# A change to a kernel

A Trainium2 kernel in Tile for eight cores. Each change is traced through the code before it is run; then its result is given, and at the end why.

## The inputs

From the reference program:

~~~python
D_MODEL = 1024
BATCH = 1
SEQ = 256
DEPTH = 1
MOBA_HEADS = 8
MOBA_HEAD_DIM = 64
MOBA_BLOCK = 256
MOBA_TOPK = 3
MOBA_Q_CHUNK = 64
DIFF_HEADS = 4
DIFF_HEAD_DIM = 64
ATTN_Q_BLOCK = 128
ROPE_THETA = 10000.0
N_GROUPS = 4
EXPERTS_PER_GROUP = 8
N_EXPERTS = N_GROUPS * EXPERTS_PER_GROUP
EXPERT_TOPK = 2
D_EXPERT = 512
NORM_EPS = 1e-6
NEG_INF = -1e30
MOBA_WIDTH = MOBA_HEADS * MOBA_HEAD_DIM
DIFF_QK_WIDTH = DIFF_HEADS * 2 * DIFF_HEAD_DIM
DIFF_V_WIDTH = DIFF_HEADS * 2 * DIFF_HEAD_DIM
_SEGMENTS = (MOBA_WIDTH, MOBA_WIDTH, MOBA_WIDTH, DIFF_QK_WIDTH, DIFF_QK_WIDTH, DIFF_V_WIDTH, D_MODEL, D_MODEL)
IN_WIDTH = sum(_SEGMENTS)
IN_SPLITS = tuple(int(s) for s in np.cumsum(_SEGMENTS)[:-1])
kernel_name = 'hybrid_moba_diffattn_hmoe_adaln'
_drawn_inputs = setup_float32
def setup_float32(seed: int = 0) -> dict:
    key = jax.random.key(0)
    ks = jax.random.split(key, 24)
    D = D_MODEL
    def nrm(k, shape, scale):
        return jax.random.normal(k, shape, jnp.float32) * scale
    return {
        'x': nrm(ks[0], (BATCH, SEQ, D), 1.0),
        'c': nrm(ks[1], (BATCH, D), 1.0),
        'w_ada': nrm(ks[2], (DEPTH, D, 6 * D), 0.5 * D ** -0.5),
        'b_ada': nrm(ks[3], (DEPTH, 6 * D), 0.02),
        'norm1_g': 1.0 + nrm(ks[4], (DEPTH, D), 0.02),
        'w_in': nrm(ks[5], (DEPTH, D, IN_WIDTH), D ** -0.5),
        'lambda_q1': nrm(ks[6], (DEPTH, DIFF_HEAD_DIM), 0.1),
        'lambda_k1': nrm(ks[7], (DEPTH, DIFF_HEAD_DIM), 0.1),
        'lambda_q2': nrm(ks[8], (DEPTH, DIFF_HEAD_DIM), 0.1),
        'lambda_k2': nrm(ks[9], (DEPTH, DIFF_HEAD_DIM), 0.1),
        'diff_subln_g': 1.0 + nrm(ks[10], (DEPTH, 2 * DIFF_HEAD_DIM), 0.02),
        'w_proj_moba': nrm(ks[11], (DEPTH, MOBA_WIDTH, D), MOBA_WIDTH ** -0.5),
        'w_proj_diff': nrm(ks[12], (DEPTH, DIFF_V_WIDTH, D), DIFF_V_WIDTH ** -0.5),
        'w_out': nrm(ks[13], (DEPTH, D, D), D ** -0.5),
        'norm2_g': 1.0 + nrm(ks[14], (DEPTH, D), 0.02),
        'w_group': nrm(ks[15], (DEPTH, D, N_GROUPS), D ** -0.5),
        'b_group': nrm(ks[16], (DEPTH, N_GROUPS), 0.01),
        'w_expert': nrm(ks[17], (DEPTH, D, N_EXPERTS), D ** -0.5),
        'b_expert': nrm(ks[18], (DEPTH, N_EXPERTS), 0.01),
        'w_gate': nrm(ks[19], (DEPTH, N_EXPERTS, D, D_EXPERT), D ** -0.5),
        'w_up': nrm(ks[20], (DEPTH, N_EXPERTS, D, D_EXPERT), D ** -0.5),
        'w_down': nrm(ks[21], (DEPTH, N_EXPERTS, D_EXPERT, D), D_EXPERT ** -0.5),
        'final_g': 1.0 + nrm(ks[22], (D,), 0.02),
    }
def setup_float32(seed=0):
    import zlib
    import numpy as np
    out = dict(_drawn_inputs(seed))
    spreads = {}
    factors = {'b_ada': 2.98,
     'norm1_g': 7.835,
     'lambda_q1': 64.0,
     'lambda_k1': 5.392,
     'lambda_q2': 4.232,
     'lambda_k2': 8.0,
     'diff_subln_g': 8.0,
     'norm2_g': 5.443,
     'b_group': 8.0,
     'b_expert': 8.0,
     'final_g': 8.065}
    for name, (base, spread) in spreads.items():
        noise = np.random.default_rng([zlib.crc32(name.encode()), seed]).standard_normal(out[name].shape)
        drawn = base * np.exp(spread * noise) if base else spread * noise
        out[name] = jnp.asarray(drawn.astype(out[name].dtype))
    for name, factor in factors.items():
        out[name] = (out[name] * factor).astype(out[name].dtype)
    return out
def setup_inputs():
    return {k: jnp.asarray(v).astype(jnp.bfloat16) for k, v in setup_float32(0).items()}
~~~

## The kernel

This version passes the check below. Parts that the changes do not touch are left out, as marked.

~~~python
import numpy as np
from concourse import mybir, bass
from concourse.masks import make_identity, make_causal_mask, make_upper_triangular
AX = ("core_a", "core_b", "hbm")
GROUPS = [list(range(8))]
f32 = mybir.dt.float32
f16 = mybir.dt.float16
bf = mybir.dt.bfloat16
ALU = mybir.AluOpType
ACTF = mybir.ActivationFunctionType
XAX = mybir.AxisListType.X
def input_shard_spec():
    return {
        "w_ada": (None, AX, None),
        "c": (None, AX),
        "w_gate": (None, AX, None, None),
        "w_up": (None, AX, None, None),
        "w_down": (None, AX, None, None),
    }
def bc(ap, axis, n):
    a = ap.unsqueeze(axis)
    shape = list(a.shape)
    shape[axis] = n
    return a.broadcast_to(shape)
def rope_consts():
    inv = 1.0 / (10000.0 ** (np.arange(0, 64, 2, dtype=np.float32) / 64))
    ang = np.arange(256, dtype=np.float32)[None, :] * inv[:, None].astype(np.float32)
    cos, sin = np.cos(ang), np.sin(ang)
    return np.stack([cos, sin], 1).astype(np.float32)
def kernel(tc, ins, outs):
    nc = tc.nc
    V, A, G, PE, SP = nc.vector, nc.scalar, nc.gpsimd, nc.tensor, nc.sync
    out = outs[0]
    def mm(o, l, r, s, e):
        return nc.tensor.matmul(o, l, r, start=s, stop=e)
    def exchange(pairs, **kw):
        with tc.collective(replica_groups=GROUPS, shared_outs=[d[:] for d, _ in pairs], sems=len(pairs)) as cc:
            incs = [cc.remote_dma_broadcast_einops(d[:], s[:], remote_sem=cc.sems[i], **kw) for i, (d, s) in enumerate(pairs)]
            for i, (d, s) in enumerate(pairs):
                cc.wait_inc(cc.sems[i], incs[i], acquire=[d[:]])
    with tc.sbuf_pool(name="sbo", bufs=1) as sbo, tc.sbuf_pool(name="sb", bufs=1) as sb, tc.psum_pool(name="ps", bufs=1) as ps:
        _n = [0]
        KB = 1024
        CAP, TOP = 64, 256
        place = {
            "wp": 0, "xg": 0, "ysp0": 4 * KB,  "ysp4": 6 * KB, "ysp6": 7 * KB, "yrp0": 8 * KB, "yrp4": 10 * KB, "yrp6": 11 * KB, "hid": 12 * KB, "fs": 14 * KB,
            "wo": 16 * KB, "ye0": 16 * KB, "ye1": 18 * KB, "sg": 20 * KB, "fo": 24 * KB, "Sg": 28 * KB, "Sw": 29 * KB, "SwT": 30 * KB,
            "hh": 32 * KB, "hl": 36 * KB, "mg": 32 * KB, "x2": 34 * KB, "h2": 35 * KB, "h2h": 36 * KB, "hs0": 37 * KB, "hs1": 38 * KB,
            "ada": 40 * KB, "weu3": 40 * KB, "H0": 48 * KB, "H1": 50 * KB,
            "xs": 53 * KB, "hf": 53 * KB, "weg3": 53 * KB,
            "wi": 61 * KB, "wed3": 61 * KB,
        }
        def T(shape, dt, name):
            _n[0] += 1
            if name in place:
                return sbo.tile(shape, dt, name=f"{name}_{_n[0]}", tag=f"{name}_{_n[0]}", offset=place[name])
            return sb.tile(shape, dt, name=f"{name}_{_n[0]}", tag=f"{name}_{_n[0]}")
        def P(tag, shape, dt=f32):
            _n[0] += 1
            return ps.tile(shape, dt, name=f"p{tag}_{_n[0]}", tag=tag)
        def after(x, *ys):
            for y in ys:
                tc.add_manual_dep(x.ins, y.ins.name, mybir.DependencyInfo(mybir.DependencyClass.NoSync, mybir.DependencyReason.DATA), reason="order")
# ... lines 64 to 66 left out
        V.memset(eps[:], 1e-6)
        def rsqrt(o, i, scale):
            A.activation(o, i, ACTF.Ln, scale=scale, bias=eps[:])
            A.activation(o, o, ACTF.Exp, scale=-0.5)
        chain = []
        def load(o, i, back=None):
            d = SP.dma_start(out=o, in_=i)
            if back:
                if len(chain) >= back:
                    tc.add_manual_dep(d.ins, chain[-back].ins.name, mybir.DependencyInfo(mybir.DependencyClass.Sync, mybir.DependencyReason.DATA), reason="pace")
                chain.append(d)
            return d
        win = ins["w_in"]
        crow = T([1, 128], bf, "crow")
        load(crow[:], ins["c"][:, :])
        ada = T([128, 6144], bf, "ada")
        load(ada[:, 0:2048], ins["w_ada"][0, :, 0:2048])
        xt = T([128, 2, 1024], bf, "xt")
        load(xt[:], ins["x"][0].rearrange("(a p) d -> p a d", p=128))
        vra = T([24, 128], bf, "vra")
        load(vra[0:16, :], ins["b_ada"][0, 0:2048].rearrange("(r p) -> r p", p=128))
        load(vra[16:24, :], ins["norm1_g"][0].rearrange("(r p) -> r p", p=128))
        ropes = T([32, 2, 256], f32, "ropes")
        load(ropes[:], nc.inline_tensor(rope_consts(), name="rope_tab")[:, :, :])
        wi = T([128, 8, 7, 64], bf, "wi")
        for j0, j1 in ((0, 4), (4, 8)):
            rows = win[0, 128 * j0:128 * j1, :].rearrange("(k p) c -> p k c", p=128)
            for i, sg_ in enumerate((0, 3, 1, 4, 2)):
                load(wi[:, j0:j1, i, :], rows[:, :, bass.ds(pid * 64 + 512 * sg_, 64)])
            load(wi[:, j0:j1, 5:7, :].rearrange("p k a c -> p k (a c)"), rows[:, :, bass.ds((pid // 2) * 128 + 2560, 128)])
        load(ada[:, 2048:4096], ins["w_ada"][0, :, 2048:4096], 3)
        vrb = T([57, 128], bf, "vrb")
        load(vrb[0:32, :], ins["b_ada"][0, 2048:6144].rearrange("(r p) -> r p", p=128))
        load(ada[:, 4096:6144], ins["w_ada"][0, :, 4096:6144], 3)
        load(vrb[32:40, :], ins["norm2_g"][0].rearrange("(r p) -> r p", p=128))
        load(vrb[40:41, :], ins["diff_subln_g"][:, :])
        wgt = T([128, 8, 256], bf, "wgt")
        load(wgt[:], win[0, :, bass.ds(pid * 256 + 3072, 256)].rearrange("(k p) c -> p k c", p=128), 3)
        lams = T([1, 4, 64], bf, "lams")
        xo = T([32, 1024], bf, "xo")
        rb = T([1, 36], bf, "rb")
        wrb = T([128, 8, 36], bf, "wrb")
        fgb = T([128, 2, 128], bf, "fgb")
        small = [(lams[:, i, :], ins[n][:, :]) for i, n in enumerate(("lambda_q1", "lambda_k1", "lambda_q2", "lambda_k2"))]
        small += [(xo[:], ins["x"][0, bass.ds(pid * 32, 32), :]), (rb[:, 0:4], ins["b_group"][:, :]), (rb[:, 4:36], ins["b_expert"][:, :])]
        small += [(wrb[:, :, 0:4], ins["w_group"][0].rearrange("(k p) c -> p k c", p=128)), (wrb[:, :, 4:36], ins["w_expert"][0].rearrange("(k p) c -> p k c", p=128))]
        small += [(fgb[32 * c:32 * c + 32], ins["final_g"][:].rearrange("(h c f) -> c h f", h=2, c=4)[c].partition_broadcast(32)) for c in range(4)]
        wp = T([128, 8, 1024], bf, "wp")
        wo = T([128, 8, 1024], bf, "wo")
        for h in range(16):
            n = ("w_proj_moba", "w_proj_diff", "w_out", "w_out")[h // 4]
            load((wp if h < 8 else wo)[:, h % 8, :], ins[n][0, 128 * (h % (8 if h >= 8 else 4)):128 * (h % (8 if h >= 8 else 4)) + 128], 4)
            if h < len(small):
                load(*small[h])
        weg, weu, wed = [], [], []
        def load_gu(e):
            weg.append(T([128, 8, 512], bf, f"weg{e}"))
            weu.append(T([128, 8, 512], bf, f"weu{e}"))
            for w, n in ((weg, "w_gate"), (weu, "w_up")):
                for h in range(4):
                    load(w[e][:, 2 * h:2 * h + 2, :], ins[n][0, e, 256 * h:256 * h + 256].rearrange("(k p) c -> p k c", p=128), 4)
        def load_down(e0):
            for e in (e0, e0 + 1):
                wed.append(T([128, 4, 1024], bf, f"wed{e}"))
            for h in range(2):
                for k in range(2):
                    for e in (e0, e0 + 1):
                        if e0 and h:
                            c = slice(512 + 256 * k, 768 + 256 * k)
                            load(wed[e][:, :, c], ins["w_down"][0, e, :, c].rearrange("(k p) c -> p k c", p=128), 4)
                        else:
                            load(wed[e][:, 2 * k:2 * k + 2, 512 * h:512 * h + 512], ins["w_down"][0, e, 256 * k:256 * k + 256, 512 * h:512 * h + 512].rearrange("(k p) c -> p k c", p=128), 4)
        load_gu(0)
        load_gu(1)
        load_down(0)
        load_gu(2)
        ident = T([128, 128], f32, "ident")
        make_identity(nc, ident[:])
        identb = T([128, 128], bf, "identb")
        G.tensor_copy(identb[:], ident[:])
        ones = T([128, 128], f32, "ones")
        G.memset(ones[:], 1.0)
        onesb = T([128, 1], bf, "onesb")
        G.memset(onesb[:], 1.0)
        cmask = T([128, 384], bf, "cmask")
        G.memset(cmask[:], 0.0)
        make_causal_mask(nc, cmask[:, 0:128], mask_val=-1e30)
        G.tensor_copy(cmask[:, 256:384], cmask[:, 0:128])
        identh = T([128, 128], f16, "identh")
        G.tensor_copy(identh[:], ident[:])
        ustr = T([128, 128], bf, "ustr")
        make_upper_triangular(nc, ustr[:], val=1.0, diag=False)
        uinc = T([128, 128], bf, "uinc")
        make_upper_triangular(nc, uinc[:], val=1.0, diag=True)
        iota_i = T([128, 64], mybir.dt.int32, "iota_i")
        G.iota(iota_i[:], pattern=[[1, 64]], base=1, channel_multiplier=0)
        iota = T([128, 64], f32, "iota")
        G.tensor_copy(iota[:], iota_i[:])
        qsum = T([128, 4, 32], f32, "qsum")
        V.tensor_reduce(qsum[:, 0, :], ident[:].rearrange("p (i t) -> p t i", i=4), XAX, ALU.add)
        for i in range(1, 4):
            G.tensor_copy(qsum[:, i, :], qsum[:, 0, :])
        perm = T([128, 128], f32, "perm")
        G.tensor_copy(perm[:].rearrange("p (h a c) -> p h a c", h=2, a=2)[:, :, 0, :], ident[:].rearrange("p (h a c) -> p h a c", h=2, a=2)[:, :, 1, :])
        G.tensor_copy(perm[:].rearrange("p (h a c) -> p h a c", h=2, a=2)[:, :, 1, :], ident[:].rearrange("p (h a c) -> p h a c", h=2, a=2)[:, :, 0, :])
        zerob = T([128, 512], bf, "zerob")
        G.memset(zerob[:], 0.0)
        rope = T([128, 2, 256], f32, "rope")
        for g in range(4):
            if g % 2:
                G.tensor_copy(rope[32 * g:32 * g + 32], ropes[:])
            else:
                G.tensor_copy(rope[32 * g:32 * g + 32, 0, :], ropes[:, 0, :])
                G.tensor_scalar(rope[32 * g:32 * g + 32, 1, :], ropes[:, 1, :], -1.0, None, ALU.mult)
        pcc = P("a", [128, 1], bf)
        nc.tensor.transpose(pcc[:], crow[:], identb[0:1, 0:1])
        cc_ = T([128, 1], f32, "cc_")
        V.tensor_copy(cc_[:], pcc[:])
        cc_ = cc_[:]
        ce = T([128, 1], f32, "ce")
        cexp = A.activation(ce[:], cc_, ACTF.Exp, scale=-1.0)
        V.tensor_scalar(ce[:], ce[:], 1.0, None, ALU.add)
        V.reciprocal(ce[:], ce[:])
        V.tensor_tensor(ce[:], ce[:], cc_, ALU.mult)
        chl = T([128, 2], f16, "chl")
        V.tensor_copy(chl[:, 0:1], ce[:])
        chl_done = V.tensor_tensor(chl[:, 1:2], ce[:], chl[:, 0:1], ALU.subtract)
        pwm = P("d", [128, 512])
        def warm(n, *prev):
            w = None
            for i in range(n):
                w2 = mm(pwm[:, 0:128], identb[:], identb[:], True, True)
                if w is None and prev:
                    after(w2, *prev)
                w = w2
            return w
        w1 = warm(14)
        def mods_part(c0, n, tag):
            pm = P(tag, [128, n, 2])
            for j in range(n):
                last = mm(pm[:, j, :], ada[:, 128 * (c0 + j):128 * (c0 + j) + 128], chl[:], True, True)
            s = T([128, n], f32, "mods")
            red = V.tensor_reduce(s[:], pm[:], XAX, ALU.add)
            g = T([128, 8, n], f32, "modg")
            exchange([(g, s)], repeat="R P F -> S P R F")
            return g, last, red
        def mods_sum(g, n, bias):
            m = T([128, n], f32, "modm")
            V.tensor_reduce(m[:], g[:].rearrange("p r c -> p c r"), XAX, ALU.add)
            V.tensor_tensor(m[:], m[:], bias, ALU.add)
            return m
        mg1, ml1, mr1 = mods_part(0, 16, "b")
        w2 = warm(40, ml1)
        pva = P("c", [128, 24], bf)
        after(nc.tensor.transpose(pva[:], vra[:], identb[0:24, 0:24]), w2)
        vca = T([128, 24], f32, "vca")
        vcopy = V.tensor_copy(vca[:], pva[:])
        ssq = T([128, 2], f32, "ssq")
        xs = T([128, 2, 1024], f32, "xs")
        xsT = [P(t, [128, 2, 256]) for t in "efgh"]
        after(A.activation(xs[:, 0, :], xt[:, 0, :], ACTF.Square, accum_out=ssq[:, 0:1]), cexp)
        after(V.scalar_tensor_tensor(xs[:, 1, :], xt[:, 1, :], 1.0, xt[:, 1, :], ALU.mult, ALU.mult, accum_out=ssq[:, 1:2]), mr1)
        r1 = T([128, 2], f32, "r1")
        rsqrt(r1[:], ssq[:], 1.0 / 1024)
        A.activation(xs[:, 0, :], xt[:, 0, :], ACTF.Copy, scale=r1[:, 0:1])
        after(vcopy, V.tensor_scalar(xs[:, 1, :], xt[:, 1, :], r1[:, 1:2], None, ALU.mult))
        for j in range(8):
            for a in range(2):
                nc.tensor.transpose(xsT[j // 2][:, j % 2, 128 * a:128 * a + 128], xs[:, a, 128 * j:128 * j + 128], ident[:])
        m1 = mods_sum(mg1, 16, vca[:, 0:16])
        sh1 = m1[:, 0:8]
        A1 = T([128, 8], f32, "A1")
        V.scalar_tensor_tensor(A1[:], m1[:, 8:16], 1.0, vca[:, 16:24], ALU.add, ALU.mult)
        hh = T([128, 8, 256], f16, "hh")
        hl = T([128, 8, 256], f16, "hl")
        hf = T([128, 8, 256], f32, "hf")
        QA, KA, V0, V1 = P("a", [128, 256]), P("b", [128, 256]), P("c", [128, 192]), P("d", [128, 192])
        for j in range(8):
            src = xsT[j // 2][:, j % 2, :]
            A.activation(hf[:, j, :], src, ACTF.Identity, bias=sh1[:, j:j + 1], scale=A1[:, j:j + 1])
            V.tensor_copy(hh[:, j, :], hf[:, j, :])
            (G if j % 3 == 2 else V).tensor_tensor(hl[:, j, :], hf[:, j, :], hh[:, j, :], ALU.subtract)
            for i, hx in enumerate((hh, hl)):
                s, e = (j == 0 and i == 0), (j == 7 and i == 1)
                mm(QA[:], wi[:, j, 0:2, :].rearrange("p a c -> p (a c)"), hx[:, j, :], s, e)
                mm(KA[:], wi[:, j, 2:4, :].rearrange("p a c -> p (a c)"), hx[:, j, :], s, e)
                wv = wi[:, j, 4:7, :].rearrange("p a c -> p (a c)")
                mm(V0[:], hx[:, j, 0:128], wv, s, e)
                qkv = mm(V1[:], hx[:, j, 128:256], wv, s, e)
        pg = [P("e", [128, 256]), None]
        def gates(j, ks, prev):
            for k in ks:
                for i, hx in enumerate((hh, hl)):
                    last = mm(pg[j][:], wgt[:, k, 128 * j:128 * j + 128], hx[:, k, :], k == 0 and i == 0, k == 7 and i == 1)
                    if k == ks[0] and i == 0:
                        after(last, prev)
            return last
        Q, K, Qs, Ks, tq, tk = [T([128, 256], f32, n) for n in ("Q", "K", "Qs", "Ks", "tq", "tk")]
        prot = P("g", [128, 2, 256])
        A.copy(Qs[:], QA[:])
        A.copy(Ks[:], KA[:])
        mm(prot[:, 0, :], perm[:], Qs[:], True, True)
        lastrot = mm(prot[:, 1, :], perm[:], Ks[:], True, True)
        V.tensor_tensor(Q[:], QA[:], rope[:, 0, :], ALU.mult)
        V.tensor_tensor(K[:], KA[:], rope[:, 0, :], ALU.mult)
        V.tensor_tensor(tq[:], prot[:, 0, :], rope[:, 1, :], ALU.mult)
        V.tensor_tensor(tk[:], prot[:, 1, :], rope[:, 1, :], ALU.mult)
        V.tensor_tensor(Q[:], Q[:], tq[:], ALU.add)
        V.tensor_tensor(K[:], K[:], tk[:], ALU.add)
        gates(0, range(8), lastrot)
        vs = [T([128, 256], f32, "vs") for _ in range(2)]
        for a, v in ((0, V0), (1, V1)):
            A.copy(vs[a][:, 0:64], v[:, 0:64])
            A.copy(vs[a][:, 64:256], v[:, 0:192])
        oT = []
        S_ = [P("a", [128, 384]), P("b", [128, 384])]
        for h in range(2):
            mm(S_[h][:], identb[:], cmask[:], True, False)
        for h in range(2):
            b0 = 64 * h
            S = S_[h]
            mm(S[:, 0:128], Q[b0:b0 + 64, 0:128], K[b0:b0 + 64, 0:128], False, False)
            smm = mm(S[:, 128:384], Q[b0:b0 + 64, 128:256], K[b0:b0 + 64, :], False, True)
        pvb = P("c", [128, 41], bf)
        after(nc.tensor.transpose(pvb[:], vrb[0:41, :], identb[0:41, 0:41]), smm)
        vcb = T([128, 41], f32, "vcb")
        V.tensor_copy(vcb[:], pvb[:])
        mg2, ml2, _ = mods_part(16, 32, "d")
        pg[1] = P("f", [128, 256])
        gates(1, range(5), ml2)
        PT_ = [P("c", [128, 384]), P("d", [128, 384])]
        for h in range(2):
            S = S_[h]
            mx = T([128, 2], f32, "mx")
            V.tensor_reduce(mx[:, 0:1], S[:, 0:128], XAX, ALU.max)
            V.tensor_reduce(mx[:, 1:2], S[:, 128:384], XAX, ALU.max)
            V.tensor_scalar(mx[:], mx[:], -0.125, None, ALU.mult)
            pr = T([128, 384], f32, "pr")
            sm = T([128, 2], f32, "sm")
            A.activation(pr[:, 0:128], S[:, 0:128], ACTF.Exp, bias=mx[:, 0:1], scale=0.125, accum_out=sm[:, 0:1])
            A.activation(pr[:, 128:384], S[:, 128:384], ACTF.Exp, bias=mx[:, 1:2], scale=0.125, accum_out=sm[:, 1:2])
            V.reciprocal(sm[:], sm[:])
            dg = T([128, 2, 128], f32, "dg")
            for a in range(2):
                dgl = V.tensor_scalar(dg[:, a, :], ident[:], sm[:, a:a + 1], None, ALU.mult)
            PT = PT_[h]
            for i in range(3):
                mm(PT[:, 128 * i:128 * i + 128], pr[:, 128 * i:128 * i + 128], dg[:, min(i, 1), :], True, True)
            pt = T([128, 384], f32, "pt")
            ptl = (A.copy if h else V.tensor_copy)(pt[:], PT[:])
            O = P("ab"[h], [128, 256])
            vsl = slice(128 * h, 128 * h + 128)
            mm(O[:, 0:128], vs[0][:, vsl], pt[:, 0:128], True, True)
            mm(O[:, 128:256], vs[0][:, vsl], pt[:, 128:256], True, False)
            oml = mm(O[:, 128:256], vs[1][:, vsl], pt[:, 256:384], False, True)
            o = T([128, 8, 32], f32, "o")
            ocp = A.copy(o[:], O[:].rearrange("p (s t) -> p s t", s=8))
            oT.append(o)
        load_gu(3)
        load_down(2)
        gates(1, range(5, 8), oml)
        m2 = mods_sum(mg2, 32, vcb[:, 0:32])
        g1, sh2, sc2, g2 = [m2[:, 8 * i:8 * i + 8] for i in range(4)]
        A2 = T([128, 8], f32, "A2")
        V.scalar_tensor_tensor(A2[:], sc2, 1.0, vcb[:, 32:40], ALU.add, ALU.mult)
        wr = T([128, 8, 36], f32, "wr")
        G.tensor_copy(wr[:], wrb[:])
        rb32 = T([1, 36], f32, "rb32")
        G.tensor_copy(rb32[:], rb[:])
        sh2b = T([128, 8, 32], f32, "sh2b")
        V.tensor_copy(sh2b[:], bc(sh2, 2, 32))
        pbias = P("e", [32, 36])
        mm(pbias[:], ones[0:1, 0:32], rb32[:], True, False)
        for j in range(8):
            mm(pbias[:], sh2b[:, j, :], wr[:, j, :], False, j == 7)
        biasr = T([32, 36], f32, "biasr")
        V.tensor_copy(biasr[:], pbias[:])
        gs = T([128, 8, 2, 32], f32, "gs")
        for j in range(2):
            A.activation(gs[:, :, j, :], pg[j][:].rearrange("p (s t) -> p s t", s=8), ACTF.Exp, scale=-1.0)
            V.tensor_scalar(gs[:, :, j, :], gs[:, :, j, :], 1e18, 1.0, ALU.min, ALU.add)
            A.activation(gs[:, :, j, :], gs[:, :, j, :], ACTF.Ln)
            A.activation(gs[:, :, j, :], gs[:, :, j, :], ACTF.Exp, scale=-1.0)
# ... lines 350 to 359 left out
        lp = T([1, 2, 64], f32, "lp")
        after(V.tensor_tensor(lp[:], lams[:, 0::2, :], lams[:, 1::2, :], ALU.mult), ptl)
        l2 = T([1, 2], f32, "l2")
        V.tensor_reduce(l2[:], lp[:], XAX, ALU.add)
        A.activation(l2[:], l2[:], ACTF.Exp)
        nlam = T([1, 1], f32, "nlam")
        V.tensor_tensor(nlam[:], l2[:, 1:2], l2[:, 0:1], ALU.subtract)
        V.tensor_scalar(nlam[:], nlam[:], -0.2, None, ALU.add)
        pl = P("c", [128, 1])
        mm(pl[:], ones[0:1, :], nlam[:], True, True)
# ... lines 370 to 419 left out
        for kh in range(2):
            for zh in range(2):
                for c in range(4):
                    cb = 4 * zh + c
                    for k in range(4 * kh, 4 * kh + 4):
                        for i, hx in enumerate((mh, ml)):
                            mm(pz[zh][:, c, :], wo[:, k, 128 * cb:128 * cb + 128], hx[:, k, :], False, kh == 1 and c == 3 and k == 7 and i == 1)
        x2 = T([128, 8, 32], f32, "x2")
        XA = T([128, 8, 32], f32, "XA")
# ... lines 429 to 432 left out
        for zh in range(2):
            c = slice(4 * zh, 4 * zh + 4)
            V.tensor_tensor(x2[:, c], pz[zh][:], bc(g1[:, c], 2, 32), ALU.mult)
            V.tensor_tensor(x2[:, c], x2[:, c], xT[:, c], ALU.add)
            A.activation(s2[:, c], x2[:, c], ACTF.Square)
            V.tensor_tensor(XA[:, c], x2[:, c], bc(A2[:, c], 2, 32), ALU.mult)
            A.copy(XAh[:, c], XA[:, c])
            for j in range(4 * zh, 4 * zh + 4):
                mm(pr_[:], XA[:, j, :], wr[:, j, :], j == 0, j == 7)
            for j in range(4 * zh, 4 * zh + 4):
                lastp2 = mm(p2[:], s2[:, j, :], ones[:, 0:1], j == 0, j == 7)
        r2 = T([32, 1], f32, "r2")
        A.activation(r2[:], p2[:], ACTF.Ln, scale=1.0 / 1024, bias=eps[0:32])
        A.activation(r2[:], r2[:], ACTF.Exp, scale=-0.5)
        pn = P("e", [32, 1024], f16)
        for j in range(8):
            lastpn = nc.tensor.transpose(pn[:, 128 * j:128 * j + 128], XAh[:, j, :], identh[:])
            if j == 0:
                after(lastpn, lastp2)
        px2 = P("f", [128, 2, 128])
        for h in range(2):
            wx = mm(px2[:, h, :], x2[:, 4 * h:4 * h + 4, :].rearrange("p c t -> p (c t)"), ident[:], True, True)
            after(wx, lastpn)
        pwm3 = P("d", [128, 512])
        for i in range(68):
            after(mm(pwm3[:, 0:128], identb[:], identb[:], True, True), wx)
        x2n = T([128, 2, 128], f32, "x2n")
        hs = [T([32, 512], f16, f"hs{i}") for i in range(2)]
        ws = T([32, 32], f16, "ws")
        lg = T([32, 36], f32, "lg")
        V.scalar_tensor_tensor(lg[:], pr_[:], r2[:], biasr[:], ALU.mult, ALU.add)
        ngm = T([32, 1], f32, "ngm")
        V.tensor_reduce(ngm[:], lg[:, 0:4], XAX, ALU.max, negate=True)
        gx = T([32, 4], f32, "gx")
        gsum = T([32, 1], f32, "gsum")
        A.activation(gx[:], lg[:, 0:4], ACTF.Exp, bias=ngm[:], accum_out=gsum[:])
        pen = T([32, 4], f32, "pen")
        V.tensor_scalar(pen[:], lg[:, 0:4], ngm[:], 0.0, ALU.add, ALU.is_lt)
        em = T([32, 32], f32, "em")
        V.scalar_tensor_tensor(em[:].rearrange("t (g e) -> t g e", g=4), bc(pen[:], 2, 8), -1e30, lg[:, 4:36].rearrange("t (g e) -> t g e", g=4), ALU.mult, ALU.add)
        m8 = T([32, 8], f32, "m8")
        V.max(m8[:], em[:])
        nm1 = T([32, 1], f32, "nm1")
        V.tensor_scalar(nm1[:], m8[:, 0:1], -1.0, None, ALU.mult)
        A.activation(hs[0][:], pn[:, 0:512], ACTF.Copy, scale=r2[:])
        ex = T([32, 32], f32, "ex")
        exi = A.activation(ex[:], em[:], ACTF.Exp, bias=nm1[:])
        after(A.activation(hs[1][:], pn[:, 512:1024], ACTF.Copy, scale=r2[:]), exi)
        esum = T([32, 1], f32, "esum")
        V.scalar_tensor_tensor(ex[:], em[:], m8[:, 1:2], ex[:], ALU.is_ge, ALU.mult, accum_out=esum[:])
        V.tensor_tensor(esum[:], esum[:], gsum[:], ALU.mult)
        V.reciprocal(esum[:], esum[:])
        V.tensor_scalar(ws[:], ex[:], esum[:], None, ALU.mult)
        after(A.copy(x2n[:], px2[:]), exi)
        H = [T([128, 2, 512], f16, f"H{i}") for i in range(2)]
        Wa = T([128, 2, 32], f16, "Wa")
        exchange([(H[0], hs[0]), (Wa, ws), (H[1], hs[1])], repeat="R t f -> S (R t) f", strict_dest=False)
        vpid = V.partition_id()
        mk = T([128, 2, 4], bf, "mk")
        wsel = Wa[:, :, bass.ds(vpid * 4, 4)]
        V.tensor_scalar(mk[:], wsel, 0.0, None, ALU.is_gt)
        pc = P("g", [128, 2, 4])
        mm(pc[:, 0, :], ustr[:], mk[:, 0, :], True, False)
        mm(pc[:, 0, :], ustr[:], mk[:, 1, :], False, True)
        mm(pc[:, 1, :], uinc[:], mk[:, 0, :], True, False)
        mm(pc[:, 1, :], ustr[:], mk[:, 1, :], False, True)
        ps1 = T([128, 2, 4], f32, "ps1")
        V.scalar_tensor_tensor(ps1[:], pc[:], 1.0, mk[:], ALU.add, ALU.mult)
        Sg = T([128, 2, 4, 64], f16, "Sg")
        for a in range(2):
            sgl = V.tensor_tensor(Sg[:, a], bc(iota[:], 1, 4), bc(ps1[:, a, :], 2, 64), ALU.is_equal)
        Wm = T([128, 2, 4], f32, "Wm")
        after(V.tensor_copy(Wm[:], wsel), sgl)
        xg = T([128, 8, 256], bf, "xg")
        def gather():
            for q in range(4):
                px = P("cdab"[q], [128, 2, 256])
                for j in range(2):
                    for a in range(2):
                        mm(px[:, j, :], H[q // 2][:, a, 128 * (2 * (q % 2) + j):128 * (2 * (q % 2) + j) + 128], Sg[:, a].rearrange("p e c -> p (e c)"), a == 0, a == 1)
                for j in range(2):
                    b = 2 * q + j
                    if q % 2:
                        A.activation(xg[:, b, :], px[:, j, :], ACTF.Identity, bias=sh2[:, b:b + 1])
                    else:
                        V.tensor_scalar(xg[:, b, :], px[:, j, :], sh2[:, b:b + 1], None, ALU.add)
        def spread(dst):
            for pr2 in range(2):
                pw = P("cd"[pr2], [128, 2, 128], bf)
                for a in range(2):
                    nc.tensor.transpose(pw[:, a, :], Sw[:, a, 2 * pr2:2 * pr2 + 2, :].rearrange("p e c -> p (e c)"), identb[:])
                A.copy(dst[:, pr2, :].rearrange("q (p a) -> q a p", a=2), pw[:])
        gather()
        Sw = T([128, 2, 4, 64], bf, "Sw")
        G.tensor_tensor(Sw[:], Sg[:], bc(Wm[:], 3, 64), ALU.mult)
        SwT = T([128, 2, 256], bf, "SwT")
# ... lines 529 to 531 left out
        sg = T([128, 4, 4, 64], f32, "sg")
# ... lines 533 to 536 left out
        for z in range(4):
            mm(yT[z][:].rearrange("p j t -> p (j t)"), zerob[:, 0:128], zerob[:], True, False)
        def gate_up(e, hid, main=True):
            pgu = P("ab"[e % 2], [128, 2, 4, 64])
            for w, i in ((weg, 0), (weu, 1)):
# ... lines 542 to 552 left out
            return last, silu, hm
        def down(pr2, c0, c1, tag, hid, prev=None):
            py = P(tag, [128, c1 - c0])
            e = 2 * pr2
            for k in range(4):
                for q in range(2):
                    last = nc.tensor.matmul(py[64 * q:64 * q + 64, :], hid[:, e + q, k, :], wed[e + q][:, k, c0:c1], start=k == 0, stop=k == 3, tile_position=(0, 64 * q))
                    if prev is not None and k == 0:
                        after(last, prev)
            (V.tensor_copy if tag == "c" else A.copy)(ye[pr2][:, c0:c1], py[:])
            return last
        def combine(pr2, b0, b1, prev, SwT, main=True):
            for j in range(b0, b1):
                last = mm(yT[j // 2][:, j % 2, :], ye[pr2][:, 128 * j:128 * j + 128], SwT[:, pr2, :], False, main and pr2 == 1 and j % 2 == 1)
                if j == b0:
                    after(last, prev)
            return last
        gate_up(0, hid)
        gl, _, _ = gate_up(1, hid)
        dl = down(0, 0, 512, "c", hid, gl)
        down(0, 512, 1024, "d", hid, dl)
        g2l, _, _ = gate_up(2, hid)
        combine(0, 0, 8, g2l, SwT)
        gl, silu, h3 = gate_up(3, hid)
# ... lines 577 to 595 left out
        fo = [T([128, 2, 256], bf, f"fo{i}") for i in range(4)]
        def tail(lastc, keep=False):
            for p, (b0, b1) in enumerate(parts):
                for j in range(b0, b1):
# ... lines 600 to 627 left out
            with tc.collective(replica_groups=GROUPS, shared_outs=[f[:] for f in fo], sems=4) as cz:
# ... lines 629 to 633 left out
                for i in range(4):
                    cz.wait_inc(cz.sems[i], tot[i], acquire=[fo[i][:]])
            for i in range(4):
                (A if i % 2 else SP).dma_start(out=out[0].rearrange("(p a) d -> p a d", a=2)[:, :, 256 * i:256 * i + 256], in_=fo[i][:])
# ... lines 638 to 662 left out
~~~

## The check

Each version is built for the chip and then run in the instruction-level simulator with its race detector on. The run must end, and the outputs must be finite and agree with the reference within bounds. A version can fail by a data race, a semaphore race, a deadlock, NaN or inf, wrong values, a read of memory that it has not written, or a refusal by the build. The simulator fills memory that was never written with NaN and refuses most reads of bytes that still belong to an earlier tile. Tile gives a tile its slot at its first write; tiles of one tag take their slots in the order in which the code first writes them, while other ready work may be reordered; a deadlock over slots is found when the kernel is built. The race detector takes semaphore waits and drains, with what follows from them, as order. Queue order serves between TensorE's matmuls and transposes, except in the row-tile case below; on another engine it does not order a compute instruction's write after an earlier compute instruction's read, whatever the distance. It also counts as data races, when nothing orders them, two engines on one PSUM bank and 32-partition quadrant, reads included; two matmuls from different row tiles of one tiling mode into one bank and quadrant; and two Pool instructions in which different Q7 cores both read or both write the same 16 partitions, the cores being counted from each operand's start partition. A wait on an engine's compute instruction covers its earlier compute instructions. Most reads of SBUF or PSUM bytes last written under another tensor's name are refused, padding included.

## Change 1, to the kernel above

~~~diff
--- before.py
+++ after.py
@@ -13,6 +13,8 @@
     return {
         "w_ada": (None, AX, None),
         "c": (None, AX),
+        "w_group": (None, AX, None),
+        "w_expert": (None, AX, None),
         "w_gate": (None, AX, None, None),
         "w_up": (None, AX, None, None),
         "w_down": (None, AX, None, None),
@@ -44,10 +46,10 @@
         CAP, TOP = 64, 256
         place = {
             "wp": 0, "xg": 0, "ysp0": 4 * KB,  "ysp4": 6 * KB, "ysp6": 7 * KB, "yrp0": 8 * KB, "yrp4": 10 * KB, "yrp6": 11 * KB, "hid": 12 * KB, "fs": 14 * KB,
-            "wo": 16 * KB, "ye0": 16 * KB, "ye1": 18 * KB, "sg": 20 * KB, "fo": 24 * KB, "Sg": 28 * KB, "Sw": 29 * KB, "SwT": 30 * KB,
+            "wo": 16 * KB, "ye0": 16 * KB, "ye1": 18 * KB, "sg": 20 * KB, "fo": 24 * KB, "Sg": 28 * KB, "Sw": 29 * KB, "SwT": 30 * KB, "fgb": 31 * KB,
             "hh": 32 * KB, "hl": 36 * KB, "mg": 32 * KB, "x2": 34 * KB, "h2": 35 * KB, "h2h": 36 * KB, "hs0": 37 * KB, "hs1": 38 * KB,
             "ada": 40 * KB, "weu3": 40 * KB, "H0": 48 * KB, "H1": 50 * KB,
-            "xs": 53 * KB, "hf": 53 * KB, "weg3": 53 * KB,
+            "xs": 53 * KB, "hf": 16 * KB, "weg3": 53 * KB,
             "wi": 61 * KB, "wed3": 61 * KB,
         }
         def T(shape, dt, name):
@@ -105,19 +107,17 @@
         lams = T([1, 4, 64], bf, "lams")
         xo = T([32, 1024], bf, "xo")
         rb = T([1, 36], bf, "rb")
-        wrb = T([128, 8, 36], bf, "wrb")
-        fgb = T([128, 2, 128], bf, "fgb")
-        small = [(lams[:, i, :], ins[n][:, :]) for i, n in enumerate(("lambda_q1", "lambda_k1", "lambda_q2", "lambda_k2"))]
+        wrl = T([128, 36], bf, "wrl")
+        fgr = T([8, 128], bf, "fgr")
+        small = [(wrl[:, 0:4], ins["w_group"][0]), (wrl[:, 4:36], ins["w_expert"][0])]
+        small += [(lams[:, i, :], ins[n][:, :]) for i, n in enumerate(("lambda_q1", "lambda_k1", "lambda_q2", "lambda_k2"))]
         small += [(xo[:], ins["x"][0, bass.ds(pid * 32, 32), :]), (rb[:, 0:4], ins["b_group"][:, :]), (rb[:, 4:36], ins["b_expert"][:, :])]
-        small += [(wrb[:, :, 0:4], ins["w_group"][0].rearrange("(k p) c -> p k c", p=128)), (wrb[:, :, 4:36], ins["w_expert"][0].rearrange("(k p) c -> p k c", p=128))]
-        small += [(fgb[32 * c:32 * c + 32], ins["final_g"][:].rearrange("(h c f) -> c h f", h=2, c=4)[c].partition_broadcast(32)) for c in range(4)]
+        small += [(fgr[:], ins["final_g"][:].rearrange("(r p) -> r p", p=128))]
         wp = T([128, 8, 1024], bf, "wp")
-        wo = T([128, 8, 1024], bf, "wo")
-        for h in range(16):
-            n = ("w_proj_moba", "w_proj_diff", "w_out", "w_out")[h // 4]
-            load((wp if h < 8 else wo)[:, h % 8, :], ins[n][0, 128 * (h % (8 if h >= 8 else 4)):128 * (h % (8 if h >= 8 else 4)) + 128], 4)
-            if h < len(small):
-                load(*small[h])
+        for h in range(8):
+            n = ("w_proj_moba", "w_proj_diff")[h // 4]
+            load(wp[:, h, :], ins[n][0, 128 * (h % 4):128 * (h % 4) + 128], 4)
+            load(*small[h])
         weg, weu, wed = [], [], []
         def load_gu(e):
             weg.append(T([128, 8, 512], bf, f"weg{e}"))
@@ -136,10 +136,6 @@
                             load(wed[e][:, :, c], ins["w_down"][0, e, :, c].rearrange("(k p) c -> p k c", p=128), 4)
                         else:
                             load(wed[e][:, 2 * k:2 * k + 2, 512 * h:512 * h + 512], ins["w_down"][0, e, 256 * k:256 * k + 256, 512 * h:512 * h + 512].rearrange("(k p) c -> p k c", p=128), 4)
-        load_gu(0)
-        load_gu(1)
-        load_down(0)
-        load_gu(2)
         ident = T([128, 128], f32, "ident")
         make_identity(nc, ident[:])
         identb = T([128, 128], bf, "identb")
@@ -169,6 +165,9 @@
         perm = T([128, 128], f32, "perm")
         G.tensor_copy(perm[:].rearrange("p (h a c) -> p h a c", h=2, a=2)[:, :, 0, :], ident[:].rearrange("p (h a c) -> p h a c", h=2, a=2)[:, :, 1, :])
         G.tensor_copy(perm[:].rearrange("p (h a c) -> p h a c", h=2, a=2)[:, :, 1, :], ident[:].rearrange("p (h a c) -> p h a c", h=2, a=2)[:, :, 0, :])
+        fsel = T([8, 2, 4, 32], bf, "fsel")
+        for h in range(2):
+            G.tensor_copy(fsel[:, h], bc(identb[0:8, 4 * h:4 * h + 4], 2, 32))
         zerob = T([128, 512], bf, "zerob")
         G.memset(zerob[:], 0.0)
         rope = T([128, 2, 256], f32, "rope")
@@ -201,39 +200,48 @@
                 w = w2
             return w
         w1 = warm(14)
-        def mods_part(c0, n, tag):
+        def mods_part(c0, n, tag, extra=()):
             pm = P(tag, [128, n, 2])
             for j in range(n):
                 last = mm(pm[:, j, :], ada[:, 128 * (c0 + j):128 * (c0 + j) + 128], chl[:], True, True)
             s = T([128, n], f32, "mods")
             red = V.tensor_reduce(s[:], pm[:], XAX, ALU.add)
             g = T([128, 8, n], f32, "modg")
-            exchange([(g, s)], repeat="R P F -> S P R F")
+            exchange([(g, s), *extra], repeat="R P F -> S P R F")
             return g, last, red
-        def mods_sum(g, n, bias):
+        def mods_sum(g, n, bias, prev=None):
             m = T([128, n], f32, "modm")
-            V.tensor_reduce(m[:], g[:].rearrange("p r c -> p c r"), XAX, ALU.add)
+            mred = V.tensor_reduce(m[:], g[:].rearrange("p r c -> p c r"), XAX, ALU.add)
+            if prev is not None:
+                after(mred, prev)
             V.tensor_tensor(m[:], m[:], bias, ALU.add)
             return m
         mg1, ml1, mr1 = mods_part(0, 16, "b")
-        w2 = warm(40, ml1)
+        w2 = warm(11, ml1)
         pva = P("c", [128, 24], bf)
-        after(nc.tensor.transpose(pva[:], vra[:], identb[0:24, 0:24]), w2)
+        pvt = nc.tensor.transpose(pva[:], vra[:], identb[0:24, 0:24])
+        after(pvt, w2)
+        w2 = warm(27, pvt)
         vca = T([128, 24], f32, "vca")
         vcopy = V.tensor_copy(vca[:], pva[:])
         ssq = T([128, 2], f32, "ssq")
         xs = T([128, 2, 1024], f32, "xs")
         xsT = [P(t, [128, 2, 256]) for t in "efgh"]
         after(A.activation(xs[:, 0, :], xt[:, 0, :], ACTF.Square, accum_out=ssq[:, 0:1]), cexp)
-        after(V.scalar_tensor_tensor(xs[:, 1, :], xt[:, 1, :], 1.0, xt[:, 1, :], ALU.mult, ALU.mult, accum_out=ssq[:, 1:2]), mr1)
+        xsq = V.scalar_tensor_tensor(xs[:, 1, :], xt[:, 1, :], 1.0, xt[:, 1, :], ALU.mult, ALU.mult, accum_out=ssq[:, 1:2])
+        after(xsq, mr1)
+        after(vcopy, xsq)
         r1 = T([128, 2], f32, "r1")
         rsqrt(r1[:], ssq[:], 1.0 / 1024)
         A.activation(xs[:, 0, :], xt[:, 0, :], ACTF.Copy, scale=r1[:, 0:1])
-        after(vcopy, V.tensor_scalar(xs[:, 1, :], xt[:, 1, :], r1[:, 1:2], None, ALU.mult))
+        xsc = V.tensor_scalar(xs[:, 1, :], xt[:, 1, :], r1[:, 1:2], None, ALU.mult)
+        after(xsc, vcopy)
         for j in range(8):
             for a in range(2):
-                nc.tensor.transpose(xsT[j // 2][:, j % 2, 128 * a:128 * a + 128], xs[:, a, 128 * j:128 * j + 128], ident[:])
-        m1 = mods_sum(mg1, 16, vca[:, 0:16])
+                xtr = nc.tensor.transpose(xsT[j // 2][:, j % 2, 128 * a:128 * a + 128], xs[:, a, 128 * j:128 * j + 128], ident[:])
+                if j == 0:
+                    after(xtr, w2)
+        m1 = mods_sum(mg1, 16, vca[:, 0:16], xsc)
         sh1 = m1[:, 0:8]
         A1 = T([128, 8], f32, "A1")
         V.scalar_tensor_tensor(A1[:], m1[:, 8:16], 1.0, vca[:, 16:24], ALU.add, ALU.mult)
@@ -245,14 +253,30 @@
             src = xsT[j // 2][:, j % 2, :]
             A.activation(hf[:, j, :], src, ACTF.Identity, bias=sh1[:, j:j + 1], scale=A1[:, j:j + 1])
             V.tensor_copy(hh[:, j, :], hf[:, j, :])
-            (G if j % 3 == 2 else V).tensor_tensor(hl[:, j, :], hf[:, j, :], hh[:, j, :], ALU.subtract)
+            (G if j in (1, 3, 5) else V).tensor_tensor(hl[:, j, :], hf[:, j, :], hh[:, j, :], ALU.subtract)
             for i, hx in enumerate((hh, hl)):
                 s, e = (j == 0 and i == 0), (j == 7 and i == 1)
                 mm(QA[:], wi[:, j, 0:2, :].rearrange("p a c -> p (a c)"), hx[:, j, :], s, e)
-                mm(KA[:], wi[:, j, 2:4, :].rearrange("p a c -> p (a c)"), hx[:, j, :], s, e)
+                qk = mm(KA[:], wi[:, j, 2:4, :].rearrange("p a c -> p (a c)"), hx[:, j, :], s, e)
+        def values(js, prev):
+            for j in js:
                 wv = wi[:, j, 4:7, :].rearrange("p a c -> p (a c)")
-                mm(V0[:], hx[:, j, 0:128], wv, s, e)
-                qkv = mm(V1[:], hx[:, j, 128:256], wv, s, e)
+                for i, hx in enumerate((hh, hl)):
+                    s, e = (j == 0 and i == 0), (j == 7 and i == 1)
+                    first = mm(V0[:], hx[:, j, 0:128], wv, s, e)
+                    if j == js[0] and i == 0:
+                        after(first, prev)
+                    last = mm(V1[:], hx[:, j, 128:256], wv, s, e)
+            return last
+        wo = T([128, 8, 1024], bf, "wo")
+        for h in range(8):
+            load(wo[:, h, :], ins["w_out"][0, 128 * h:128 * h + 128], 4)
+            if h + 8 < len(small):
+                load(*small[h + 8])
+        load_gu(0)
+        load_gu(1)
+        load_down(0)
+        load_gu(2)
         pg = [P("e", [128, 256]), None]
         def gates(j, ks, prev):
             for k in ks:
@@ -265,7 +289,8 @@
         prot = P("g", [128, 2, 256])
         A.copy(Qs[:], QA[:])
         A.copy(Ks[:], KA[:])
-        mm(prot[:, 0, :], perm[:], Qs[:], True, True)
+        vl = values(range(0, 2), qk)
+        after(mm(prot[:, 0, :], perm[:], Qs[:], True, True), vl)
         lastrot = mm(prot[:, 1, :], perm[:], Ks[:], True, True)
         V.tensor_tensor(Q[:], QA[:], rope[:, 0, :], ALU.mult)
         V.tensor_tensor(K[:], KA[:], rope[:, 0, :], ALU.mult)
@@ -273,27 +298,30 @@
         V.tensor_tensor(tk[:], prot[:, 1, :], rope[:, 1, :], ALU.mult)
         V.tensor_tensor(Q[:], Q[:], tq[:], ALU.add)
         V.tensor_tensor(K[:], K[:], tk[:], ALU.add)
-        gates(0, range(8), lastrot)
-        vs = [T([128, 256], f32, "vs") for _ in range(2)]
-        for a, v in ((0, V0), (1, V1)):
-            A.copy(vs[a][:, 0:64], v[:, 0:64])
-            A.copy(vs[a][:, 64:256], v[:, 0:192])
+        vl = values(range(2, 6), lastrot)
         oT = []
         S_ = [P("a", [128, 384]), P("b", [128, 384])]
         for h in range(2):
-            mm(S_[h][:], identb[:], cmask[:], True, False)
+            after(mm(S_[h][:], identb[:], cmask[:], True, False), vl)
         for h in range(2):
             b0 = 64 * h
             S = S_[h]
             mm(S[:, 0:128], Q[b0:b0 + 64, 0:128], K[b0:b0 + 64, 0:128], False, False)
             smm = mm(S[:, 128:384], Q[b0:b0 + 64, 128:256], K[b0:b0 + 64, :], False, True)
-        pvb = P("c", [128, 41], bf)
-        after(nc.tensor.transpose(pvb[:], vrb[0:41, :], identb[0:41, 0:41]), smm)
+        vl = values(range(6, 8), smm)
+        vs = [T([128, 256], f32, "vs") for _ in range(2)]
+        for a, v in ((0, V0), (1, V1)):
+            cp = (A.copy, V.tensor_copy)[a]
+            cp(vs[a][:, 0:64], v[:, 0:64])
+            cp(vs[a][:, 64:256], v[:, 0:192])
+        pvb = P("h", [128, 41], bf)
+        after(nc.tensor.transpose(pvb[:], vrb[0:41, :], identb[0:41, 0:41]), vl)
         vcb = T([128, 41], f32, "vcb")
         V.tensor_copy(vcb[:], pvb[:])
-        mg2, ml2, _ = mods_part(16, 32, "d")
+        wrg = T([128, 8, 36], bf, "wrg")
+        mg2, ml2, _ = mods_part(16, 32, "g", [(wrg, wrl)])
         pg[1] = P("f", [128, 256])
-        gates(1, range(5), ml2)
+        gates(0, range(4), ml2)
         PT_ = [P("c", [128, 384]), P("d", [128, 384])]
         for h in range(2):
             S = S_[h]
@@ -324,13 +352,14 @@
             oT.append(o)
         load_gu(3)
         load_down(2)
-        gates(1, range(5, 8), oml)
+        gl = gates(0, range(4, 8), oml)
+        gates(1, range(8), gl)
         m2 = mods_sum(mg2, 32, vcb[:, 0:32])
         g1, sh2, sc2, g2 = [m2[:, 8 * i:8 * i + 8] for i in range(4)]
         A2 = T([128, 8], f32, "A2")
         V.scalar_tensor_tensor(A2[:], sc2, 1.0, vcb[:, 32:40], ALU.add, ALU.mult)
         wr = T([128, 8, 36], f32, "wr")
-        G.tensor_copy(wr[:], wrb[:])
+        G.tensor_copy(wr[:], wrg[:])
         rb32 = T([1, 36], f32, "rb32")
         G.tensor_copy(rb32[:], rb[:])
         sh2b = T([128, 8, 32], f32, "sh2b")
@@ -457,6 +486,10 @@
         for i in range(68):
             after(mm(pwm3[:, 0:128], identb[:], identb[:], True, True), wx)
         x2n = T([128, 2, 128], f32, "x2n")
+        pfg = P("h", [128, 2, 128])
+        for h in range(2):
+            after(mm(pfg[:, h, :], fsel[:, h].rearrange("r c t -> r (c t)"), fgr[:], True, True), wx)
+        fgb = T([128, 2, 128], f32, "fgb")
         hs = [T([32, 512], f16, f"hs{i}") for i in range(2)]
         ws = T([32, 32], f16, "ws")
         lg = T([32, 36], f32, "lg")
@@ -482,7 +515,8 @@
         V.scalar_tensor_tensor(ex[:], em[:], m8[:, 1:2], ex[:], ALU.is_ge, ALU.mult, accum_out=esum[:])
         V.tensor_tensor(esum[:], esum[:], gsum[:], ALU.mult)
         V.reciprocal(esum[:], esum[:])
-        V.tensor_scalar(ws[:], ex[:], esum[:], None, ALU.mult)
+        wsl = V.tensor_scalar(ws[:], ex[:], esum[:], None, ALU.mult)
+        after(V.tensor_copy(fgb[:], pfg[:]), wsl)
         after(A.copy(x2n[:], px2[:]), exi)
         H = [T([128, 2, 512], f16, f"H{i}") for i in range(2)]
         Wa = T([128, 2, 32], f16, "Wa")
~~~

### Trace

1. Hunks in order.
- Spec: `w_group` and `w_expert` become sharded on dim 1, so each core holds 128 rows.
- `place`: `fgb` goes to 31 KB and `hf` moves from 53 KB to 16 KB.
- Loads: `wrl` [128,36] and `fgr` [8,128] replace `wrb` and the broadcast `fgb`; `small` is reordered; the `wo` loads leave the early loop.
- `load_gu(0)`, `load_gu(1)`, `load_down(0)` and `load_gu(2)` move after the projection loop.
- `fsel` [8,2,4,32] is added, written by Pool.
- `mods_part` takes extra exchange pairs; `mods_sum` takes an order edge; the warm-up is split 11 + 27; V-engine edges change.
- The V0/V1 matmuls move to `values`, in three parts; the `hl` subtractions on Pool become j = 1, 3, 5.
- PSUM tags: `pvb` c to h, the second mods d to g; the gate groups are reordered.
- `vs[1]` is copied by VectorE. `wr` comes from `wrg`. `pfg` (bank h) and an f32 `fgb` are added.

2. Shard shapes. `w_group` is (1,1024,4), so a core sees `ins["w_group"][0]` as [128,4], and `w_expert` as [128,32]. They fill `wrl[:, 0:4]` and `wrl[:, 4:36]`: 36 columns, all written. The exchange uses `"R P F -> S P R F"` into `wrg` [128,8,36], so `wrg[p, r, :]` is core r's row p, global row 128r+p. The old form `"(k p) c -> p k c"` gave the same.
Does rank order match shard order? For `w_ada` it did not matter, since the result is summed over ranks. It matters now. The later exchange `"R t f -> S (R t) f"` places rows loaded from `pid * 32`, which ties R to pid. `wsel` at `vpid * 4` pairs pid with the sharded expert weights, which ties the shard to pid. The order is consistent.

3. Semaphores of that exchange. `sems=len(pairs)` is 2; pair i increments `cc.sems[i]`, and `cc.wait_inc(cc.sems[i], incs[i], acquire=[d[:]])` waits per pair. `G.tensor_copy(wr[:], wrg[:])` follows the acquire. No semaphore is shared. The source `wrl` is loaded at `small[0]` and `small[1]`, before anything that waits on the projections, so the exchange does not wait on a blocked load.

4. Is every entry of `small` loaded? Its length is 2 + 4 + 3 + 1 = 10. The `wp` loop takes h = 0..7: `wrl` twice, the four lambdas, `xo`, `rb[:, 0:4]`. The `wo` loop takes `small[8]` (`rb[:, 4:36]`) at h = 0 and `small[9]` (`fgr`) at h = 1; at h = 2 the test `h + 8 < len(small)` fails. All ten are issued. `wp` still gets rows 128*(h%4) of the two projections, and `wo[:, h]` gets `w_out` rows 128h, as before.

5. The overlap of `hf` and `wo`. `hf` is 8·256·4 = 8192 bytes at 16..24 KB; `wo` is 16 KB at 16..32 KB. `hf` is written by `A.activation(hf[:, j, :], ...)` and last read by the `hl` subtractions. Only then does the code create `wo` and issue its loads. The load must wait for the V and Pool readers of `hf`, which is a tile release.
Could this close a cycle on SP? `hf` needs `m1` (first exchange), `xsT`, and `vca`; their loads (`crow`, `ada[:, 0:2048]`, `xt`, `vra`) are earlier on SP. The `hl` readers need `hf` and `hh` only. Every load that the second exchange uses (`ada` rest, `vrb`, `wrl`) also precedes `wo`. The blocked queue therefore holds nothing that `hf` needs.
If `wo` took the bytes first, `hf` would wait on a tile whose readers need it. The code order, with `wo` created after the last `hf` read, stands against that; `weg3` over `xs` is arranged likewise. How the placed pool orders two tags is not printed, so a residue of risk stays.

6. The other overlaps. `weg3` (53..61 KB) now follows only `xs`; `wed3` (61..69 KB) follows `wi`, whose last reader is `values(range(6, 8), smm)`, before `load_down(2)` in the code. `weu3` (40..48 KB) follows `ada`, read last by the second `mods_part`. Indices of `weg`, `weu` and `wed` are appended in the same order 0, 1, 2, 3.
`fgb` is 2·128·4 = 1024 bytes at 31..32 KB, inside old `wo`, clear of `SwT` (30..31 KB) and `hh` (from 32 KB). It is first written after `wx`, which depends on `x2`, and so on all `wo` matmuls.

7. Value of `fgb`. `fsel[r, h, c, t] = ident[r, 4h+c]`, so the product row (c,t) column f is `fgr[4h+c, f] = final_g[512h + 128c + f]`. The old load, `"(h c f) -> c h f"` on partitions 32c.., gives the same element. Operands are bf16 with K = 8 at partition 0, and each `pfg[:, h, :]` is one complete group; a second `start` clears bits but no data. VectorE copies fp32 PSUM to fp32 SBUF, which is legal. Readers of `fgb` are in the omitted tail; an f32 operand in place of bf16 keeps the values.

8. Order edges on VectorE: `xsq` after `mr1`, `vcopy` after `xsq`, `xsc` after `vcopy`, `mred` after `xsc`. `vcopy` needs `pvt`, which follows 11 warm matmuls after `ml1`. On TensorE: `pvt`, 27 warm matmuls, then the j = 0 transposes, which need `xs`. Neither chain points back, so there is no cycle.

9. `values`. V0 and V1 start at j = 0, i = 0 and end at j = 7, i = 1; calls cover 0..1, 2..5, 6..7, so j = 0..7 once each. `hx` covers both halves as before. Between calls the banks a, b and g are written, never c or d, so no `start` clears the open groups. The Trainium skill makes the zero region one bank, which keeps this safe. `qkv` has no printed user.
`vs[0]` is copied by ScalarE from bank c and `vs[1]` by VectorE from bank d, after each group's last matmul; the banks differ.

10. PSUM tags by code order. Bank h: `xsT[3]`, `pvb`, perhaps omitted tiles, `pfg`. Bank g: `xsT[2]`, `prot`, the mods; the mods wait for the `tq` and `tk` reads. Banks c, d: V0/V1, then `PT_`, released by the `vs` copies, which precede. Bank e: `pg[0]` for k = 0..3 then 4..7, start at 0 and end at 7, then `pbias`, which waits for the later-coded `gs` read; that read needs only `pg[0]`, hence no loop. `pg[1]` runs k = 0..7 whole in bank f.
If an omitted tile such as `pr_` sits in h, `pfg` waits for `lg`, and `lg` needs nothing of `pfg`.

11. Pool additions. `fsel` copies and the `hl` ops start at partition 0, so cores meet their own partitions. Space in `sb`: minus 576 and 512, plus 72, 256, 512 and 576, about 0.3 KiB; small growth.

12. Weighing. No printed line yields a fault. The riskiest new access is the `wo` load over `hf`; its place after the last `hl` read, with no earlier dependence on SP's later loads, closes it as far as the lines show. A deadlock there is the leading alternative, then wrong values from rank order. The version is expected to pass.

Verdict before the run: it passes the check (chance of passing: 73 in 100).

### Result

The version passed the check.

## Why change 1 passed

A near version deadlocked:

~~~text
concourse.bass_interp.DeadlockException: Deadlock detected!
Tile hf_61_397 (needed by I-402, InstActivation from kernel.py::260) is waiting for a slot of tag 'hf_61' (without tag= or offset=, a tile's tag is its name) of pool 'sbo' (bufs=1); live tiles on the bytes of that tag's free slots: wo_16_146.
Tile weu3_102_627 (needed by I-632, InstDMACopy from kernel.py::75) is waiting for a slot of tag 'weu3_102' (without tag= or offset=, a tile's tag is its name) of pool 'sbo' (bufs=1); live tiles on the bytes of that tag's free slots: ada_3_110.
If tiles on the same bytes must be live at the same time, give one of them other bytes, for example with offset= or a larger ring window.
[cut]
~~~

From that version to this one:

~~~diff
--- before.py
+++ after.py
@@ -115,10 +115,8 @@
         small += [(fgr[:], ins["final_g"][:].rearrange("(r p) -> r p", p=128))]
         wp = T([128, 8, 1024], bf, "wp")
-        wo = T([128, 8, 1024], bf, "wo")
-        for h in range(16):
-            n = ("w_proj_moba", "w_proj_diff", "w_out", "w_out")[h // 4]
-            load((wp if h < 8 else wo)[:, h % 8, :], ins[n][0, 128 * (h % (8 if h >= 8 else 4)):128 * (h % (8 if h >= 8 else 4)) + 128], 4)
-            if h < len(small):
-                load(*small[h])
+        for h in range(8):
+            n = ("w_proj_moba", "w_proj_diff")[h // 4]
+            load(wp[:, h, :], ins[n][0, 128 * (h % 4):128 * (h % 4) + 128], 4)
+            load(*small[h])
         weg, weu, wed = [], [], []
         def load_gu(e):
@@ -139,8 +137,4 @@
                         else:
                             load(wed[e][:, 2 * k:2 * k + 2, 512 * h:512 * h + 512], ins["w_down"][0, e, 256 * k:256 * k + 256, 512 * h:512 * h + 512].rearrange("(k p) c -> p k c", p=128), 4)
-        load_gu(0)
-        load_gu(1)
-        load_down(0)
-        load_gu(2)
         ident = T([128, 128], f32, "ident")
         make_identity(nc, ident[:])
@@ -275,4 +269,13 @@
                     last = mm(V1[:], hx[:, j, 128:256], wv, s, e)
             return last
+        wo = T([128, 8, 1024], bf, "wo")
+        for h in range(8):
+            load(wo[:, h, :], ins["w_out"][0, 128 * h:128 * h + 128], 4)
+            if h + 8 < len(small):
+                load(*small[h + 8])
+        load_gu(0)
+        load_gu(1)
+        load_down(0)
+        load_gu(2)
         pg = [P("e", [128, 256]), None]
         def gates(j, ks, prev):
~~~

The riskiest placement is `"hf": 16 * KB`. `hf` takes 8·256·4 = 8192 bytes at 16..24 KB, inside `wo`'s 16384 bytes at 16..32 KB. Tile's rule decides: a tile takes its slot at its first write and holds it until its last use.

Here `wo = T([128, 8, 1024], bf, "wo")` and its loads come after the loop that writes `hf` and reads it for `hh` and `hl`. So `wo` waits for those reads, and the loads that they need all stand earlier on SP.

In the near version `wo` was created and loaded in the early `for h in range(16)` loop. The message reports that `hf_61_397`, needed by I-402, waits for bytes on which `wo_16_146` is live. `wo` is freed only by the `pz` matmuls. These need the attention result, which needs Q, K and V, which need `hh` and `hl`, hence `hf`: a cycle.

The second line, `weu3_102_627` behind `ada_3_110`, is likely a consequence. The second `mods_part` reads `ada` into bank g, which `prot` holds until the rotation is read, and that too is downstream of `hf`.

In the earlier passing kernel the early `wo` loads were harmless because `hf` lay at 53 KB, on the bytes of `xs`.

On a chip. No chip run of this version is shown, and a pass in the simulator leaves that open.

The trace in hindsight. The forecast was right. Step 5 decided it: it worked out the shared bytes, named the bad order ("If `wo` took the bytes first, `hf` would wait on a tile whose readers need it") and closed it by the place of `wo` after the last `hf` read. The near run shows exactly that bad order.

The result settles step 5's residue for these two tiles, and step 2's rank order, at least in the simulator; the general rule is that tiles placed by offset on overlapping bytes keep their first writes in program order, each waiting for the last use of the tiles written earlier on its bytes. Steps 7 and 10 leaned on left-out lines: the readers of `fgb`, and any omitted tile of bank h.

To carry over. When a tile is moved by `offset=` onto the bytes of another, compare the first writes in code order: if the other tile is written first and its readers depend on the moved one, Tile deadlocks at build, so its first load must stand after the moved tile's first write, and the moved tile's uses must need nothing that waits on that load.
